# A change to a kernel

A Trainium2 kernel in raw Bass. Each change is traced through the code before it is run; then its result is given, and at the end why.

## The inputs

From the reference program:

~~~python
D_MODEL = 1024
BATCH = 1
SEQ = 256
DEPTH = 2
N_EVEN = (DEPTH + 1) // 2
N_ODD = DEPTH // 2
A_QK_DIM = 64
A_V_DIM = 2 * A_QK_DIM
A_WIDTH = D_MODEL // 2
A_HEADS = A_WIDTH // A_V_DIM
ROPE_DIM = A_QK_DIM // 4
ROPE_THETA = 500000.0
Q_BLOCK = 128
B_WIDTH = D_MODEL // 2
B_HEADS = 8
B_HEAD_DIM = B_WIDTH // B_HEADS
CONV_WIDTH = 4
LRU_C = 8.0
IN_WIDTH = 3 * A_WIDTH + 2 * B_WIDTH
POOL_WINDOWS = (2, 4, 8, 16)
POOL_GROUPS = len(POOL_WINDOWS)
POOL_GROUP_DIM = D_MODEL // POOL_GROUPS
FFN_DIM = 2816
N_EXPERTS = 8
TOP_K = 2
EXPERT_DIM = 3584
NORM_EPS = 1e-6
SUBLN_EPS = 1e-5
DEPTH_2 = 1
GRID_W = 64
CTX_LEN = 256
CHUNK = 64
F_TINY = 1e-30
DN_HEADS = 4
DN_DK = 128
DN_DV = 128
DN_QK = DN_HEADS * DN_DK
DN_V = DN_HEADS * DN_DV
CONV_K = 3
HG_HEADS = 4
HG_DK = 128
HG_DV = 128
HG_K = HG_HEADS * HG_DK
HG_V = HG_HEADS * HG_DV
N_GROUPS = 4
EXPERTS_PER_GROUP = 8
N_EXPERTS_2 = N_GROUPS * EXPERTS_PER_GROUP
TOP_K_IN_GROUP = 2
D_EXPERT = D_MODEL // 2
MOE_BLOCK = 128
def setup_inputs(seed=0):
    out = dict(first_inputs(seed))
    for name, value in second_inputs(seed + 1).items():
        if name != "x":
            out[name + "_2"] = value
    return out
def setup_inputs(seed=0):
    import zlib
    import numpy as np
    out = dict(_drawn_inputs(seed))
    spreads = {}
    factors = {'rg_ba': 8.0,
     'rg_bx': 8.0,
     'ctx_2': 4.888,
     'c_ctx_2': 8.0,
     'b_ada_2': 3.017,
     'g_mix_2': 8.0,
     'g_ffn_2': 5.401,
     'g_final_2': 7.408,
     'dn_norm_g_2': 8.0,
     'hg_norm_g_2': 8.0,
     'b_router_grp_2': 8.0,
     'b_router_exp_2': 35.772}
    for name, (base, spread) in spreads.items():
        noise = np.random.default_rng([zlib.crc32(name.encode()), seed]).standard_normal(out[name].shape)
        drawn = base * np.exp(spread * noise) if base else spread * noise
        out[name] = jnp.asarray(drawn.astype(out[name].dtype))
    for name, factor in factors.items():
        out[name] = (out[name] * factor).astype(out[name].dtype)
    return out
~~~

## The kernel

This version passes the check below. Parts that the changes do not touch are left out, as marked.

~~~python
import math
from contextlib import ExitStack
import numpy as np
import concourse.bass as bass
from concourse import mybir
F32 = mybir.dt.float32
ALU = mybir.AluOpType
ACT = mybir.ActivationFunctionType
AX = mybir.AxisListType
P = 128
D = 1024
KC = D // P
S = 256
NT = S // P
H = 4
EPS = 1e-6
SUB_EPS = 1e-5
FFN = 2816
E1, F1 = 8, 3584
E2, F2 = 32, 512
UW = 512
C1, C2 = 96, 64
NSLOT = 6
SLOT = 4096
LEVELS = (1, 2, 4, 8, 16, 32, 64)
BIG = 1.0e30
LN_TINY = 1e-30
C_ID, C_ONE, C_LE, C_GE, C_IOTA = 0, 128, 256, 384, 512
C_LVL = 640
N_CONST = C_LVL + 14 * 128
C1_ROT, C1_COS, C1_SIN, C1_MASK = 0, 128, 384, 640
N_CONST1 = 896
ROWS_A = [("ln_mix_even", 8), ("subln_g", 1), ("conv_w", 16), ("conv_b", 4), ("rg_ba", 4), ("rg_bx", 4),
          ("rg_lam", 4), ("ln_ffn_even", 8), ("ln_mix_odd", 8), ("ln_ffn_odd", 8)]
ROWS_B = [("c_2", 8), ("c_ctx_2", 8), ("b_ada_2", 48), ("g_mix_2", 8), ("g_ffn_2", 8), ("dn_conv_2", 36),
          ("dn_norm_g_2", 1), ("hg_lb_logits_2", 4), ("hg_norm_g_2", 1)]
def row_offsets(rows):
    at, out = 0, {}
    for name, n in rows:
        out[name] = (at, n)
        at += n
    return out, at
OFF_A, NA = row_offsets(ROWS_A)
OFF_B, NB = row_offsets(ROWS_B)
SHARED = {
# ... lines 46 to 105 left out
    s_, t_ = np.arange(S)[:, None], np.arange(S)[None, :]
# ... lines 107 to 110 left out
def build(nc, ins, out):
    ctx = ExitStack()
    with ctx:
        sems, count = {}, {}
        def sem(name):
            if name not in sems:
                sems[name] = ctx.enter_context(nc.semaphore(name))
            return sems[name]
# ... lines 119 to 128 left out
        def inc(name):
            if name not in shared:
                return sem(name)
            k = emitted[name] = emitted.get(name, 0) + 1
            group, value = place[name, k]
            emitted[group] = emitted.get(group, 0) + 1
            assert emitted[group] == value, (name, k)
            return sem(group)
        def at(name, value):
            if name not in shared:
                return sem(name), value
            group, total = place[name, value]
            return sem(group), total
        def sb(name, shape):
            return ctx.enter_context(nc.sbuf_tensor(name, shape, F32))
        ring = sb("ring", [P, NSLOT, SLOT])
# ... lines 145 to 153 left out
        NAR = 18700
        arena = sb("arena", [P, NAR])
        ps = ctx.enter_context(nc.psum_tensor("ps", [P, 8, 512], F32))
        def area(off, *dims):
            n = int(np.prod(dims))
            assert off + n <= NAR, (off, dims)
            v = arena[:, off:off + n]
            if len(dims) == 2:
                return v.rearrange("p (a b) -> p a b", a=dims[0])
            if len(dims) == 3:
                return v.rearrange("p (a b c) -> p a b c", a=dims[0], b=dims[1])
            if len(dims) == 4:
                return v.rearrange("p (a b c d) -> p a b c d", a=dims[0], b=dims[1], c=dims[2])
            return v
        taken = [0]
        def sm(*dims):
            n = int(np.prod(dims))
            o = taken[0]
            taken[0] += n
            assert taken[0] <= 640
            v = small[:, o:o + n]
            if len(dims) == 2:
                v = v.rearrange("p (a b) -> p a b", a=dims[0])
            if len(dims) == 3:
                v = v.rearrange("p (a b c) -> p a b c", a=dims[0], b=dims[1])
            return v
        flat = ps[:, :, :].rearrange("p b n -> p (b n)")
        def bank(b, *dims):
            v = ps[:, b, :]
            if len(dims) == 2:
                v = ps[:, b, 0:dims[0] * dims[1]].rearrange("p (a b) -> p a b", a=dims[0])
            return v
# ... lines 186 to 190 left out
        def level_mask(n, transposed):
            o = C_LVL + 256 * n + (P if transposed else 0)
            return table[:, o:o + P]
        def colA(name, i=0, n=1):
            o = OFF_A[name][0] + i
            return pA[:, o:o + n]
        def colB(name, i=0, n=1):
            o = OFF_B[name][0] + i
            return pB[:, o:o + n]
        def over(ap, n):
            shape = list(ap.shape)
            return ap[..., None].to_broadcast(shape + [n])
        def rep(ap, m):
            return ap[:, None, :].to_broadcast([P, m, ap.shape[-1]])
# ... lines 205 to 233 left out
        poolT = area(5120, KC, S)
        rw1 = area(17000, KC, E1)
        xnA = xn
        un_sg = area(2048, 3, P)
# ... lines 238 to 266 left out
        rounds_i = [ctx.enter_context(nc.sbuf_tensor("rounds%d" % i, [P, 1], mybir.dt.int32)) for i in range(2)]
# ... lines 268 to 290 left out
        WK = [[area(8192 + 4608 * d + 512 * i, H, P) for i in range(9)] for d in range(2)]
# ... lines 292 to 328 left out
        def cols(name, c0, n=512, k=KC):
            w = ins[name]
            if len(w.shape) == 3:
                w = w[0]
            return w[:, c0:c0 + n].rearrange("(k p) n -> p k n", p=P), k, n
        def rows(name, r0, k):
            w = ins[name]
            if len(w.shape) == 3:
                w = w[0]
            return w[r0:r0 + k * P, :].rearrange("(k p) n -> p k n", p=P), k, D
        plan = [("win%d" % i, *cols("w_in_even", 512 * i), done)
                for i, done in enumerate((("qk_proj", 2), ("qk_proj", 4), ("v_proj", 1), ("xb_proj", 1), ("gb_proj", 1)))]
        plan += [("ada%d" % i, *cols("w_ada_2", 512 * i), ("ada", i // 4 + 1)) for i in range(12)]
        plan += [("wout%d" % i, *cols("w_out_even", 512 * i), ("y_ready", i + 1)) for i in range(2)]
        FU = [(u * UW, min(UW, FFN - u * UW)) for u in range(-(-FFN // UW))]
        for u, (f0, n) in enumerate(FU):
            seen = (f0 + n) // P
            plan += [("fg%d" % u, *cols("ffn_wg", f0, n), ("gu_ready", seen)),
                     ("fu%d" % u, *cols("ffn_wu", f0, n), ("gu_ready", seen)),
                     ("fd%d" % u, *rows("ffn_wd", f0, n // P), ("down_done", seen))]
        plan += [("band", ins["k_band"].rearrange("(k p) g t -> p k (g t)", p=P), NT, 4 * S, ("pool_ready", 1))]
        plan += [("poolw", ins["pool_w"][0].rearrange("g (k p) n -> p (g k) n", p=P), 8, S, ("pool_y", 1))]
        while len(plan) % NSLOT:
            plan.append(("pad%d" % len(plan), None, 0, 0, ("down_done", 1)))
        M1 = len(plan)
        U1 = F1 // UW
        UNITS = E1 * U1
        number = {e[0]: i for i, e in enumerate(plan)}
        COL = {"k": 512, "v": 1024, "q": 0, "zd": 1536, "hq": 2064, "f0": 2576, "hi": 3600, "f1": 3088, "hz": 4112,
               "gd0": 4624, "gd1": 5136, "gh0": 5648, "gh1": 6160}
        READ = {"k": ("k_proj", 4), "v": ("v2_proj", 4), "q": ("q_proj", 1), "zd": ("zd_proj", 1), "hq": ("hq_proj", 1),
                "hi": ("hi_proj", 1), "f0": ("f_proj", 1), "f1": ("f_proj", 2), "hz": ("hz_proj", 1),
                "gd0": ("gate_proj", 1), "gd1": ("gate_proj", 2), "gh0": ("gate_proj", 3), "gh1": ("gate_proj", 4)}
        plan2 = [(n, *cols("w_in_2", c), READ[n]) for n, c in COL.items()]
        plan2 += [("brd", *rows("w_br_dn_2", 0, 4), ("br", 4)), ("brh", *rows("w_br_hg_2", 0, 4), ("br", 8))]
        plan2 += [("wo%d" % i, *cols("w_out_2", 512 * i), ("y2_ready", i + 1)) for i in range(2)]
        while len(plan2) % NSLOT:
            plan2.append(("padb%d" % len(plan2), None, 0, 0, ("y2_ready", 1)))
        P2 = M1 + 3 * UNITS
        M2 = P2 + len(plan2)
        number.update({e[0]: P2 + i for i, e in enumerate(plan2)})
        PAIRS = E2 // 2
        def entry(i):
            return plan[i] if i < M1 else plan2[i - P2]
        TILE = ((2, 3, 0, 1), (3, 2, 1, 0))
        def p1_count(s_, d, l):
            return 12 * s_ + 2 * (l - 1) + d + 1
        def aoff_count(s_, d, l):
            return 12 * s_ + 2 * (l - 1) + d + 1
        def tu_count(s_, d, l):
            return 14 * s_ + 2 * l + d + 1
        def permuted(ap):
            return ap.rearrange("p (r c) -> p c r", r=4)
        def slot(i, k, n):
            return ring[:, i % NSLOT, 0:k * n].rearrange("p (k n) -> p k n", k=k)
        block = ctx.enter_context(nc.Block())
        @block.sync
        def _(sp):
            def load(i, before):
                _, src, k, n, _ = entry(i)
                if before:
                    sp.wait_ge(*at(before[0], before[1]))
                if src is None:
                    sp.sem_inc(sem("loaded%d" % (i % NSLOT)), 16)
                else:
                    sp.dma_start(slot(i, k, n), src).then_inc(inc("loaded%d" % (i % NSLOT)), 16)
            def stream_units(x, R, first):
                def load(e, w, j, up, down):
                    for t, (name, k) in enumerate((("moe_wg", KC), ("moe_wu", KC), ("moe_wd", 4))):
                        s_ = 3 * (w % 2) + t
                        if up is None:
                            if first[s_]:
                                sp.wait_ge(*at(first[s_][0], first[s_][1]))
                        elif t < 2:
                            sp.wait_ge(*at("m1_up", up))
                        else:
                            sp.wait_ge(*at("m1_dn", down))
                        src = ins[name][0][e, :, j * UW:(j + 1) * UW] if t < 2 else ins[name][0][e, j * UW:(j + 1) * UW, :]
                        sp.dma_start(ring[:, s_, :].rearrange("p (k n) -> p k n", k=k), src.rearrange("(k p) n -> p k n", p=P))\
                            .then_inc(inc("%sloaded%d" % ("" if x == "m" else "x1_", s_)), 16)
                for w in range(2 * U1):
                    n = R * UNITS + w - 1
                    load(w // U1, w, w % U1, n if w >= 2 else None, n)
                with sp.Fori(1, E1 // 2) as p:
                    for w in range(2 * U1):
                        n = R * UNITS + 2 * U1 * p + w - 1
                        load(2 * p + w // U1, w, w % U1, n, n)
            def overflow_units():
                sp.wait_ge(*at("rounds1_ready", 1))
                rounds = sp.value_load(rounds_i[0][0:1, 0:1], min_val=1, max_val=8)
                with sp.If(rounds > 1):
                    sp.wait_ge(*at("m1_dn", UNITS))
                    with sp.Fori(1, rounds) as r:
                        stream_units("x", r, [None] * NSLOT)
                        sp.wait_ge(*at("m1_dn", r * UNITS + UNITS))
                        sp.sem_inc(sem("rounds_streamed"), 1)
            def stream_pairs(x, R, first):
                def load_pair(p, need):
                    for part, w in enumerate([ins[n][0] for n in ("w_exp_gate_2", "w_exp_up_2", "w_exp_down_2")]):
                        if part == 0 and need is not None:
                            sp.wait_ge(*at("m2_g", need))
                        if part == 1 and need is not None:
                            sp.wait_ge(*at("m2_u", need))
                        if part == 2 and need is not None:
                            sp.wait_ge(*at("m2_dn", need))
                        for j in range(2):
                            s_ = 3 * j + part
                            if first[s_] and need is None:
                                sp.wait_ge(*at(first[s_][0], first[s_][1]))
                            dst = ring[:, s_, :].rearrange("p (k n) -> p k n", k=KC if part < 2 else 4)
                            sp.dma_start(dst, w[2 * p + j, :, :].rearrange("(k p) n -> p k n", p=P))\
                                .then_inc(inc("%sloaded%d" % ("" if x == "m" else "x2_", s_)), 16)
                load_pair(0, None)
                with sp.Fori(1, PAIRS) as p:
                    load_pair(p, R + p)
            def overflow_pairs():
                sp.wait_ge(*at("rounds2_ready", 1))
                rounds = sp.value_load(rounds_i[1][0:1, 0:1], min_val=1, max_val=8)
                with sp.If(rounds > 1):
                    sp.wait_ge(*at("m2_dn", PAIRS))
                    with sp.Fori(1, rounds) as r:
                        stream_pairs("x", r * PAIRS, [None] * NSLOT)
                        sp.wait_ge(*at("m2_dn", r * PAIRS + PAIRS))
                        sp.sem_inc(sem("rounds_streamed"), 1)
            before = [None] * NSLOT
            for i in range(len(plan)):
                if i == 1:
                    sp.wait_ge(*at("rows_in", 16 * (len(ROWS_A) + len(ROWS_B))))
                    sp.wait_ge(*at("x_in", 16))
                    sp.wait_ge(*at("table_in", 16))
                load(i, before[i % NSLOT])
                before[i % NSLOT] = plan[i][4]
            stream_units("m", 0, before)
            overflow_units()
            before = [("m1_up", UNITS - 1), ("m1_up", UNITS - 1), ("m1_dn", UNITS - 1), ("m1_up", UNITS), ("m1_up", UNITS), ("m1_dn", UNITS)]
            for i in range(P2, M2):
                load(i, before[i % NSLOT])
                before[i % NSLOT] = entry(i)[4]
            stream_pairs("m", 0, before)
            overflow_pairs()
            sp.wait_ge(*at("result", 1))
            sp.dma_start(out[0].rearrange("(t p) d -> p t d", p=P), res[:, :, :]).then_inc(inc("out_stored"), 16)
            sp.wait_ge(*at("out_stored", 16))
        @block.tensor
        def _(pe):
            mm = nc.tensor.matmul
            def take(name):
                i = number[name]
                _, src, k, n, _ = entry(i)
                pe.wait_ge(*at("loaded%d" % (i % NSLOT), 16 * (i // NSLOT + 1)))
                return slot(i, k, n)
            def chain(outp, pairs):
                n = len(pairs)
                for i, (l, r) in enumerate(pairs):
                    last = mm(outp, l, r, start=(i == 0), stop=(i == n - 1))
                return last
            def ada(g):
# ... lines 486 to 497 left out
            def ada_cols(g):
                pe.wait_ge(*at("mod_row", g + 1))
                if g == 2:
                    pe.wait_ge(*at("mod_part", 1))
                for m in range(4):
                    last = nc.tensor.transpose(ps[:, (7, 4, 7)[g], m * P:(m + 1) * P], modrow[:, g % 2, m * P:(m + 1) * P], ident)
                last.then_inc(inc("ada_cols"), 1)
            def norm_T(i, x_at=None):
                pe.wait_ge(*at("xn_ready", (i if x_at is None else x_at) + 1))
                for c in range(KC):
                    for t in range(NT):
                        last = nc.tensor.transpose(ps[:, c // 2, (c % 2) * S + t * P:(c % 2) * S + (t + 1) * P],
                                                   xn[:, t, c * P:(c + 1) * P], ident)
                    if c % 2:
                        last.then_inc(inc("xnT_ready"), 1)
            def mlp_up(g, u, j, n, T, hsrc):
                if n >= 4:
                    pe.wait_ge(*at("act_ready", n - 3))
                chain(ps[:, n % 4, 0:T], [(g[:, k, j * P:(j + 1) * P], hsrc[:, k, :]) for k in range(KC)])
                last = chain(ps[:, n % 4, 256:256 + T], [(u[:, k, j * P:(j + 1) * P], hsrc[:, k, :]) for k in range(KC)])
                last.then_inc(inc("gu_ready"), 1)
                return last
            def units_round(x, R):
                ld = "" if x == "m" else "x1_"
                ld0 = M1 // NSLOT if x == "m" else (R - 1) * (UNITS // 2)
                G_ = E1 + 1
                def gather(g, b):
# ... lines 525 to 536 left out
                def scatter(k, b):
                    pe.wait_ge(*at("m1_y", R * E1 + k + 1))
                    pe.wait_ge(*at("m1_gcT", R * G_ + k + 1))
                    for t in range(NT):
                        for r in range(3):
                            for q in range(4):
                                last = mm(ps[:, 4 + q, t * S:(t + 1) * S], un_GcT[32 * q:32 * q + 32, 1 - b, 3 * t + r, :],
                                          ysb[32 * q:32 * q + 32, r * S:(r + 1) * S], start=(r == 0), stop=(r == 2))
                    last.then_inc(inc("m1_scat"), 1)
                def expert(e, b, n0, h0):
                    x_ = xgT[:, b, 0:KC * C1].rearrange("p (k c) -> p k c", k=KC)
                    def up(j):
                        w = b * U1 + j
                        par = w % 2
                        for s_ in (3 * par, 3 * par + 1):
                            pe.wait_ge(*at("%sloaded%d" % (ld, s_), (ld0 + h0 + w // 2) * 16 + 16))
                        gu = ring[:, 3 * par:3 * par + 2, :].rearrange("p m (k n) -> p m k n", k=KC)
                        for r in range(3):
                            for k in range(KC):
                                for q in range(4):
                                    last = mm(flat[32 * q:32 * q + 32, S * r:S * r + S], x_[:, k, 32 * r:32 * r + 32],
                                              gu[:, :, k, q * P:(q + 1) * P], start=(k == 0), stop=(k == KC - 1))
                        last.then_inc(inc("m1_up"), 1)
                    def turn(j):
                        pe.wait_ge(*at("m1_act", n0 + j + 1))
                        for r in range(3):
                            last = nc.tensor.transpose(ps[:, 2, r * P:(r + 1) * P], un_act[:, r, :], ident)
                        last.then_inc(inc("m1_T"), 1)
                    def down(j):
                        w = b * U1 + j
                        s_ = 3 * (w % 2) + 2
                        pe.wait_ge(*at("%sloaded%d" % (ld, s_), (ld0 + h0 + w // 2) * 16 + 16))
                        pe.wait_ge(*at("m1_aT", n0 + j + 1))
                        if j == 0:
                            pe.wait_ge(*at("m1_added", (R * G_ + e) * 2 + 2))
                        d_ = ring[:, s_, :].rearrange("p (k n) -> p k n", k=4)
                        for c in range(4):
                            for r in range(3):
                                for q in range(4):
                                    last = mm(flat[32 * q:32 * q + 32, 3 * 512 + S * r:3 * 512 + S * r + S], un_actT[:, c, r, :],
                                              d_[:, c, q * S:(q + 1) * S], start=(j == 0 and c == 0 and r != 1),
                                              stop=(j == U1 - 1 and c == 3), skip_group_check=True)
                        last.then_inc(inc("m1_dn"), 1)
                    pe.wait_ge(*at("m1_xg", R * G_ + e + 1))
                    up(0)
                    scatter(e, b)
                    turn(0)
                    for j in range(1, U1):
                        up(j)
                        down(j - 1)
                        turn(j)
                    gather(e + 1, 1 - b)
                    down(U1 - 1)
                gather(0, 0)
                with pe.Fori(0, E1 // 2) as p:
                    for b in range(2):
                        expert(2 * p + b, b, R * UNITS + 2 * U1 * p + U1 * b, U1 * p)
                scatter(E1, 0)
            def pairs_round(x, R):
                ld = "" if x == "m" else "x2_"
                ld0 = M2 // NSLOT if x == "m" else (R - 1) * PAIRS
                G_ = PAIRS + 1
                def weights(s_, k):
                    return ring[:, s_, :].rearrange("p (k n) -> p k n", k=k)
                def gather(g, b):
                    pe.wait_ge(*at("m2_G", R * G_ + g + 1))
                    if not isinstance(g, int):
                        pe.wait_ge(*at("m2_added", (R * G_ + g) * 2 - 1))
                    elif x == "x":
                        pe.wait_ge(*at("m2_added", (R * G_ + g) * 2))
                    for k in range(KC):
                        chain(ps[:, 2 + k // 4, (k % 4) * P:(k % 4 + 1) * P],
                              [(xnA[:, t, k * P:(k + 1) * P], m_G[:, t, :]) for t in range(NT)])
                    for t in range(NT):
                        last = nc.tensor.transpose(ps[:, 7, t * P:(t + 1) * P], m_Gc[:, t, :], ident)
                    last.then_inc(inc("m2_gath"), 1)
                def scatter(k, b):
                    pe.wait_ge(*at("m2_y", R * PAIRS + k + 1))
                    pe.wait_ge(*at("m2_gcT", R * G_ + k + 1))
                    for t in range(NT):
                        for c in range(2):
                            last = mm(ps[:, (6 if t == 0 else 4) + c, :], GcT[:, 1 - b, t, :], ysb[:, c * 512:(c + 1) * 512],
                                      start=True, stop=True)
                        last.then_inc(inc("m2_scat"), 1)
                def pair(p, b):
                    x_ = xgT[:, b, :].rearrange("p (k c) -> p k c", k=KC)
                    pe.wait_ge(*at("m2_xg", R * G_ + p + 1))
                    for part, name in ((0, "m2_g"), (1, "m2_u")):
                        for j in range(2):
                            pe.wait_ge(*at("%sloaded%d" % (ld, 3 * j + part), (ld0 + p) * 16 + 16))
                        for k in range(KC):
                            for j in range(2):
# ... lines 629 to 637 left out
                    for j in range(2):
                        pe.wait_ge(*at("%sloaded%d" % (ld, 3 * j + 2), (ld0 + p) * 16 + 16))
                    pe.wait_ge(*at("m2_aT", R * PAIRS + p + 1))
                    pe.wait_ge(*at("m2_added", (R * G_ + p) * 2 + 2))
# ... lines 642 to 652 left out
            def routed_pairs():
                pe.wait_ge(*at("sel2_ready", 1))
                E = E2
# ... lines 656 to 665 left out
            def routed_units():
                pe.wait_ge(*at("sel1_ready", 1))
                E = E1
                mm(ps[:, 7, 0:E], tri_le, seli[:, 0, 0:E], start=True, stop=True)
                chain(ps[:, 7, E:2 * E], [(ones, seli[:, 0, 0:E]), (tri_le, seli[:, 1, 0:E])])
                chain(ps[:, 7, 2 * E:3 * E], [(ones, seli[:, 0, 0:E]), (ones, seli[:, 1, 0:E])]).then_inc(inc("rank1_sum"), 1)
                pe.wait_ge(*at("rounds1_ready", 1))
                pe.sem_inc(sem("m1_y"), 1)
                units_round("m", 0)
                rounds = pe.value_load(rounds_i[0][0:1, 0:1], min_val=1, max_val=8)
                with pe.If(rounds > 1):
                    with pe.Fori(1, rounds) as r:
                        units_round("x", r)
# ... lines 679 to 860 left out
            for s_ in range(4):
# ... lines 862 to 879 left out
                for d in range(2):
                    n, b = 2 * s_ + d, 4 * d
                    A = WK[d][0]
# ... lines 883 to 966 left out
                        def tok(k):
                            if t < NT:
                                return hxp[:, k, t * P:(t + 1) * P]
                            return hT[:, k, t * P:(t + 1) * P]
# ... lines 971 to 1074 left out
        def _(ve):
            V = nc.vector
            def done(ins_, name="ve_step"):
                count[name] = count.get(name, 0) + 1
                ins_.then_inc(inc(name), 1)
                ve.wait_ge(*at(name, count[name]))
            def norm(i, src=res):
                ve.wait_ge(*at("sumsq", i + 1))
                done(V.tensor_scalar(ms, ss, 1.0 / D, EPS, ALU.mult, ALU.add), "ms_ready")
                ve.wait_ge(*at("rstd_ready", i + 1))
                for t in range(NT):
                    last = V.tensor_scalar(xn[:, t, :], src[:, t, :], rstd[:, t:t + 1], None, ALU.mult)
                done(last, "xn_ready")
            def norm_copy(i, gain):
                for b in range(4):
                    ve.wait_ge(*at("xnT_ready", 4 * nT[0] + b + 1))
                    last = V.tensor_tensor(hTx[:, 2 * b:2 * b + 2, :], bank(b, 2, S), over(gain[:, 2 * b:2 * b + 2], S), ALU.mult)
                nT[0] += 1
                done(last, "hT_ready")
            nT = [0]
            def norm_modulate(dst, gain, shift, name):
                for c in range(KC):
                    ve.wait_ge(*at("xnT_ready", 4 * nT[0] + c // 2 + 1))
                    last = V.tensor_scalar(dst[:, c, :], ps[:, c // 2, (c % 2) * S:(c % 2 + 1) * S], gain[:, c:c + 1],
                                           shift[:, c:c + 1], ALU.mult, ALU.add)
                nT[0] += 1
                done(last, name)
            def top(E, lg_, m, oh):
                done(V.tensor_reduce(m, lg_, AX.X, ALU.max))
                done(V.tensor_tensor(oh, lg_, over(m, E), ALU.is_equal))
                done(V.scalar_tensor_tensor(oh, oh, -64.0, iota[:, None, 0:E].to_broadcast([P, NT, E]), ALU.mult, ALU.add))
                done(V.tensor_reduce(i1_, oh, AX.X, ALU.min))
                done(V.tensor_tensor(oh, oh, over(i1_, E), ALU.is_equal))
# ... lines 1108 to 1137 left out
            def units_round(x, R, copy):
                G_ = E1 + 1
                def select(g):
                    for t in range(NT):
                        e = slice(g, g + 1) if isinstance(g, int) else bass.ds(g, 1)
                        V.tensor_scalar(m_G[:, t, 0:C1], iota[:, 0:C1], rank[:, t, e], None, ALU.is_equal)
                        spread = iota[:, 0:C1].rearrange("p (r s) -> p r s", r=3)[:, :, None, :].to_broadcast([P, 3, 4, 32])
                        last = V.tensor_scalar(un_Gc[:, t, :, :, :], spread, rank[:, t, e], comb[:, t, e], ALU.is_equal, ALU.mult)
                    last.then_inc(inc("m1_G"), 1)
                def gathered(g, b):
                    ve.wait_ge(*at("m1_gath", R * G_ + g + 1))
                    copy(xgT[:, b, 0:KC * C1].rearrange("p (k c) -> p k c", k=KC)).then_inc(inc("m1_xg"), 1)
                def add(k):
                    ve.wait_ge(*at("m1_scat", R * G_ + k + 1))
                    for t in range(NT):
                        a_ = res[:, t, :].rearrange("p (q n) -> p q n", q=4)
                        V.tensor_tensor(a_, a_, ps[:, 4:8, t * S:(t + 1) * S], ALU.add).then_inc(inc("m1_added"), 1)
                up_ = flat[:, 0:3 * S].rearrange("p (r m n) -> p r m n", r=3, m=2)[:, :, 1, :]
                select(0)
                gathered(0, 0)
                with ve.Fori(0, E1 // 2) as p:
                    for b in range(2):
                        e = 2 * p + b
                        n0 = R * UNITS + 2 * U1 * p + U1 * b
                        select(e + 1)
                        for j in range(U1):
                            ve.wait_ge(*at("m1_sg", n0 + j + 1))
                            V.tensor_tensor(un_act, un_sg, up_, ALU.mult).then_inc(inc("m1_act"), 1)
                            if j == 0:
                                add(e)
                        gathered(e + 1, 1 - b)
                add(E1)
            def routed_units(copy):
                units_round("m", 0, copy)
                ve.wait_ge(*at("m1_added", 2 * E1 + 2))
                rounds = ve.value_load(rounds_i[0][0:1, 0:1], min_val=1, max_val=8)
                with ve.If(rounds > 1):
                    with ve.Fori(1, rounds) as r:
                        V.tensor_scalar(rank[:, :, 0:E1 + 1], rank[:, :, 0:E1 + 1], -float(C1), None, ALU.add).then_inc(inc("x1_rank"), 1)
                        V.memset(ysb, 0.0).then_inc(inc("x1_rank"), 1)
                        ve.wait_ge(*at("x1_rank", 2 * r))
                        units_round("x", r, copy)
                        ve.wait_ge(*at("m1_added", (r + 1) * (2 * E1 + 2)))
                        ve.sem_inc(sem("rounds_added"), 1)
            def pairs_round(x, R, copy):
                G_ = PAIRS + 1
                def select(g):
                    for t in range(NT):
                        for j in range(2):
                            o, e = C2 * j, (slice(2 * g + j, 2 * g + j + 1) if isinstance(g, int) else bass.ds(2 * g + j, 1))
                            V.tensor_scalar(m_G[:, t, o:o + C2], iota[:, 0:C2], rank[:, t, e], None, ALU.is_equal)
                            last = V.tensor_scalar(m_Gc[:, t, o:o + C2], iota[:, 0:C2], rank[:, t, e], comb[:, t, e], ALU.is_equal, ALU.mult)
                    last.then_inc(inc("m2_G"), 1)
                def gathered(g, b):
                    ve.wait_ge(*at("m2_gath", R * G_ + g + 1))
                    copy(xgT[:, b, :].rearrange("p (k c) -> p k c", k=KC)).then_inc(inc("m2_xg"), 1)
                def add(k):
                    for t in range(NT):
                        ve.wait_ge(*at("m2_scat", (R * G_ + k) * 2 + t + 1))
                        a_ = facc[:, t, :].rearrange("p (c n) -> p c n", c=2)
                        o = 6 if t == 0 else 4
                        V.tensor_tensor(a_, a_, ps[:, o:o + 2, :], ALU.add).then_inc(inc("m2_added"), 1)
# ... lines 1200 to 1211 left out
            def routed_pairs(copy):
                pairs_round("m", 0, copy)
                ve.wait_ge(*at("m2_added", 2 * PAIRS + 2))
                rounds = ve.value_load(rounds_i[1][0:1, 0:1], min_val=1, max_val=8)
                with ve.If(rounds > 1):
                    with ve.Fori(1, rounds) as r:
                        V.tensor_scalar(rank[:, :, 0:E2 + 2], rank[:, :, 0:E2 + 2], -float(C2), None, ALU.add).then_inc(inc("x2_rank"), 1)
                        V.memset(ysb, 0.0).then_inc(inc("x2_rank"), 1)
                        ve.wait_ge(*at("x2_rank", 2 * r))
                        pairs_round("x", r, copy)
                        ve.wait_ge(*at("m2_added", (r + 1) * (2 * PAIRS + 2)))
                        ve.sem_inc(sem("rounds_added"), 1)
# ... lines 1224 to 1234 left out
            LAM_INIT = 0.8 - 0.6 * math.exp(-0.3 * 0)
# ... lines 1236 to 1266 left out
            def mod_part(g):
                ve.wait_ge(*at("ada_cols", g + 1))
                done(V.tensor_tensor(mod[:, 16 * g:16 * g + 16, :].rearrange("p (j m) v -> p j m v", j=4),
                                     ps[:, (7, 4, 7)[g], :].rearrange("p (m j c) -> p j m c", m=4, j=4)[:, :, :, 0:2],
                                     over(colB("b_ada_2", 16 * g, 16).rearrange("p (j m) -> p j m", j=4), 2), ALU.add), "mod_part")
# ... lines 1272 to 1334 left out
            NFC = FFN // P
# ... lines 1336 to 1372 left out
            def copy1(x_):
                C = C1
                for b in range(2):
                    last = V.tensor_tensor(x_[:, 4 * b:4 * b + 4, :], bank(5 + b, 4, C), over(gain[:, 4 * b:4 * b + 4], C), ALU.mult)
                return last
# ... lines 1378 to 1388 left out
            def conv(dst, c0, n):
                for m in range(4):
                    last = V.tensor_scalar(dst(m), xraw[:, m, 0:n, 0:S], colB("dn_conv_2", c0 + m), None, ALU.mult)
                done(last)
                for tap in (1, 2):
                    for m in range(4):
                        last = V.scalar_tensor_tensor(dst(m), xraw[:, m, 0:n, tap:tap + S], colB("dn_conv_2", 12 * tap + c0 + m),
                                                      dst(m), ALU.mult, ALU.add)
                    if tap == 1:
                        done(last)
                return last
            def halves(buf):
                return lambda m: buf[:, m, :].rearrange("p (a b) -> p a b", a=2)
# ... lines 1402 to 1435 left out
            for s_ in range(4):
                x_part = s_ >= 2
                for d in range(2):
# ... lines 1439 to 1443 left out
                    R = bank(b + 1, 4, P)
# ... lines 1445 to 1449 left out
                for d in range(2):
                    n, b, t = 2 * s_ + d, 4 * d, TILE[d][s_]
                    A, D_, DT = WK[d][0], WK[d][6], WK[d][8]
# ... lines 1453 to 1468 left out
                for l in range(1, len(LEVELS)):
                    for d in range(2):
                        T, U = WK[d][4], WK[d][5]
# ... lines 1472 to 1493 left out
            def gated(i, o_, g_, dst, src_of):
                ve.wait_ge(*at("rs_done", i + 1))
                done(V.scalar_tensor_tensor(rs, rs, g_, o_, ALU.mult, ALU.mult))
                ve.wait_ge(*at("z_silu", i + 1))
                done(V.tensor_tensor(dst, src_of(rs), src_of(zs), ALU.mult), "y_gated")
# ... lines 1499 to 1534 left out
                def mask(l):
                    n = 8 * d + l
                    ve.wait_ge(*at("att_ready", n + 1))
                    for t in range(NT):
                        pt = bank(4 + 2 * (l % 2) + t, 4, P)
                        if l == 0:
                            last = V.tensor_tensor(attT[:, t, :, :], pt, rep(ident, 4), ALU.mult)
                        else:
                            last = V.copy_predicated(attT[:, t, :, :], rep(level_mask(l - 1, d == 0).bitcast(mybir.dt.int32), 4), pt)
                    done(last, "att_masked")
# ... lines 1545 to 1551 left out
                    def half(v, side):
                        return v.rearrange("p h (n s b) -> p (h n) s b", s=2, b=b)[:, :, side, :]
                    def half_k(v, side):
                        return v.rearrange("p h (n s b) -> p h n s b", s=2, b=b)[:, :, :, side, :]
# ... lines 1556 to 1617 left out
            def copy2(x_):
                C = P
                for b in range(2):
                    for k in range(4):
                        c = 4 * b + k
                        last = V.tensor_scalar(x_[:, c, :], ps[:, 2 + b, k * C:(k + 1) * C], gM[:, c:c + 1],
                                               mod[:, 24 + c, 0:1], ALU.mult, ALU.add)
                return last
# ... lines 1626 to 1634 left out
        def _(ac):
            def act(*a, **k):
                return nc.scalar.activation(*a, **k)
            def done(ins_, name="ac_step"):
                count[name] = count.get(name, 0) + 1
                ins_.then_inc(inc(name), 1)
                ac.wait_ge(*at(name, count[name]))
            def norm(i, src=res, need=None):
                name, value = need or ("res_ready", i)
                ac.wait_ge(*at(name, value))
                for t in range(NT):
                    last = act(xn[:, t, :], src[:, t, :], ACT.Square, accum_out=ss[:, t:t + 1])
                done(last, "sumsq")
                ac.wait_ge(*at("ms_ready", i + 1))
                done(act(lnv, ms, ACT.Ln))
                done(act(rstd, lnv, ACT.Exp, scale=-0.5), "rstd_ready")
            def route(i):
                ac.wait_ge(*at("top%d_diff" % i, 1))
                done(act(e2_, dm, ACT.Exp), "top%d_exp" % i)
                ac.wait_ge(*at("rounds%d_ready" % i, 1))
            def units_round(x, R):
                G_ = E1 + 1
                def turned(g, b):
                    ac.wait_ge(*at("m1_gath", R * G_ + g + 1))
                    act(un_GcT[:, b, 0:4, :].rearrange("p i q -> p (i q)"), ps[:, 7, :], ACT.Copy)
                    ac.wait_ge(*at("m1_xg", R * G_ + g + 1))
                    act(un_GcT[:, b, 4:6, :], ps[:, 5:7, 4 * C1:512], ACT.Copy).then_inc(inc("m1_gcT"), 1)
                gate = flat[:, 0:3 * S].rearrange("p (r m n) -> p r m n", r=3, m=2)[:, :, 0, :]
                turned(0, 0)
                with ac.Fori(0, E1 // 2) as p:
                    for b in range(2):
                        e = 2 * p + b
                        n0 = R * UNITS + 2 * U1 * p + U1 * b
                        for j in range(U1):
                            ac.wait_ge(*at("m1_up", n0 + j + 1))
                            act(un_sg, gate, ACT.Silu).then_inc(inc("m1_sg"), 1)
                            ac.wait_ge(*at("m1_T", n0 + j + 1))
                            act(un_actT.rearrange("p c r s -> p r c s"), ps[:, 2, 0:3 * P].rearrange("p (r c s) -> p r c s", r=3, c=4), ACT.Copy)\
                                .then_inc(inc("m1_aT"), 1)
                        turned(e + 1, 1 - b)
                        ac.wait_ge(*at("m1_dn", n0 + U1))
                        act(ysb[:, 0:3 * S], flat[:, 3 * 512:3 * 512 + 3 * S], ACT.Copy).then_inc(inc("m1_y"), 1)
            def routed_units():
                units_round("m", 0)
                rounds = ac.value_load(rounds_i[0][0:1, 0:1], min_val=1, max_val=8)
                with ac.If(rounds > 1):
                    with ac.Fori(1, rounds) as r:
                        units_round("x", r)
            def pairs_round(x, R):
                G_ = PAIRS + 1
                def turned(g, b):
                    ac.wait_ge(*at("m2_gath", R * G_ + g + 1))
                    act(GcT[:, b, :, :], ps[:, 7, 0:NT * P].rearrange("p (t q) -> p t q", t=NT), ACT.Copy).then_inc(inc("m2_gcT"), 1)
                turned(0, 0)
                with ac.Fori(0, PAIRS // 2) as q:
                    for b in range(2):
                        p = 2 * q + b
                        n = R * PAIRS + p + 1
                        ac.wait_ge(*at("m2_g", n))
                        act(pr_sg, ps[:, 0, :], ACT.Silu).then_inc(inc("m2_sg"), 1)
                        ac.wait_ge(*at("m2_T", n))
                        act(pr_actT, ps[:, 0, :].rearrange("p (c q) -> p c q", c=4), ACT.Copy).then_inc(inc("m2_aT"), 1)
                        turned(p + 1, 1 - b)
                        ac.wait_ge(*at("m2_dn", n))
                        act(ysb.rearrange("p (c n) -> p c n", c=2), ps[:, 4:6, :], ACT.Copy).then_inc(inc("m2_y"), 1)
            def routed_pairs():
                pairs_round("m", 0)
                rounds = ac.value_load(rounds_i[1][0:1, 0:1], min_val=1, max_val=8)
                with ac.If(rounds > 1):
                    with ac.Fori(1, rounds) as r:
                        pairs_round("x", r)
            ac.dma_start(rowsA[OFF_A["ln_mix_even"][0]:8, :], ins["ln_mix_even"][0].rearrange("(r d) -> r d", d=P)).then_inc(inc("rows_in"), 16)
            for name, n in ROWS_A[1:]:
                o = OFF_A[name][0]
                v = ins[name][0]
                if len(v.shape) == 2:
                    v = v.rearrange("a b -> (a b)")
                ac.dma_start(rowsA[o:o + n, :], v.rearrange("(r d) -> r d", d=P)).then_inc(inc("rows_in"), 16)
            for name, n in ROWS_B:
                o = OFF_B[name][0]
                v = ins[name] if name == "c_ctx_2" else ins[name][0]
                if len(v.shape) == 2:
                    v = v.rearrange("a b -> (a b)")
# ... lines 1718 to 1733 left out
            def mod_rows(i0, i1):
                for i in range(i0, i1):
                    ac.wait_ge(*at("ada", i + 1))
                    if i >= 2:
                        ac.wait_ge(*at("ada_cols", i - 1))
                    act(modrow[:, i % 2, :], ps[:, 5 + i % 2, :], ACT.Copy).then_inc(inc("mod_row"), 1)
# ... lines 1740 to 1893 left out
        def _(po):
            G = nc.gpsimd
            po.dma_start(res[:, :, :], ins["x"][0].rearrange("(t p) d -> p t d", p=P)).then_inc(inc("x_in"), 16)
            po.dma_start(table[:, :], ins["k_table"]).then_inc(inc("table_in"), 16)
            po.dma_start(const1, ins["k_table1"]).then_inc(inc("table1_in"), 16)
            for i, name in enumerate(("lam_q1", "lam_q2", "lam_k1", "lam_k2")):
                po.dma_start(lamv[:, i, :], ins[name].to_broadcast([P, 64])).then_inc(inc("lam_in"), 16)
            po.wait_ge(*at("hT_ready", 1))
            G.memset(wgate, 0.0).then_inc(inc("wgate_zero"), 1)
            po.wait_ge(*at("wgate_zero", 1))
            for g, name in enumerate(("rg_wa", "rg_wx")):
                for h in range(8):
                    o = 64 * (h % 2)
                    po.dma_start(wgate[o:o + 64, g, h // 2, o:o + 64], ins[name][0, h]).then_inc(inc("wgate_in"), 16)
            po.wait_ge(*at("act_ready", 1))
            po.dma_start(cres, ins["ctx_2"][0].rearrange("(t p) d -> p t d", p=P)).then_inc(inc("ctx_in"), 16)
            po.dma_start(rw1, ins["router_w"][0].rearrange("(k p) e -> p k e", p=P)).then_inc(inc("router1_in"), 16)
            po.dma_start(brow, ins["pool_scale"].to_broadcast([P, D])).then_inc(inc("pool_scale_in"), 16)
            po.dma_start(fgrow, ins["final_g"][None, :].to_broadcast([P, D])).then_inc(inc("fgrow_in"), 16)
            po.dma_start(wba[:, :, :], ins["w_in_2"][0, :, 2048:2064].rearrange("(k p) n -> p k n", p=P)).then_inc(inc("wba_in"), 16)
            po.dma_start(alog, ins["dn_a_log_2"][0].rearrange("a b -> (a b)")[None, :].to_broadcast([P, 8])).then_inc(inc("dt_in"), 16)
            po.dma_start(dtb, ins["dn_dt_bias_2"][0].rearrange("a b -> (a b)")[None, :].to_broadcast([P, 8])).then_inc(inc("dt_in"), 16)
            po.wait_ge(*at("bg_ready", 1))
            po.wait_ge(*at("vTok_ready", 1))
# ... lines 1918 to 1957 left out
            with nc.allow_non_contiguous_dma(reason="router columns"):
                po.dma_start(wre[:, :, 0:4], ins["w_router_grp_2"][0].rearrange("(k p) n -> p k n", p=P)).then_inc(inc("router2_in"), 16)
                po.dma_start(wre[:, :, 4:36], ins["w_router_exp_2"][0].rearrange("(k p) n -> p k n", p=P)).then_inc(inc("router2_in"), 16)
            po.dma_start(brt[:, 0:4], ins["b_router_grp_2"].to_broadcast([P, 4])).then_inc(inc("router2_in"), 16)
            po.dma_start(brt[:, 4:36], ins["b_router_exp_2"].to_broadcast([P, 32])).then_inc(inc("router2_in"), 16)
            po.dma_start(glrow, ins["g_final_2"][None, :].to_broadcast([P, D])).then_inc(inc("glrow_in"), 16)
NAMES = ["x", "ln_mix_even", "w_in_even", "lam_q1", "lam_k1", "lam_q2", "lam_k2", "subln_g", "conv_w", "conv_b",
         "rg_wa", "rg_ba", "rg_wx", "rg_bx", "rg_lam", "w_out_even", "ln_ffn_even", "ffn_wg", "ffn_wu", "ffn_wd",
# ... lines 1966 to 1970 left out
def kernel(**inputs):
# ... lines 1972 to 1974 left out
    arrays, ins = {}, {}
    given = {name: inputs[name] for name in NAMES}
    given.update(constants())
    for name, a in given.items():
        a = np.ascontiguousarray(a)
        arrays["in_" + name] = a
        ins[name] = nc.dram_tensor("in_" + name, a.shape, mybir.dt.from_np(a.dtype), kind="ExternalInput").ap()
    out = nc.dram_tensor("out_0", (1, S, D), F32, kind="ExternalOutput").ap()
# ... lines 1983 to 1986 left out
~~~

## The check

Each version is built for the chip and then run in the instruction-level simulator with its race detector on. The run must end, and the outputs must be finite and agree with the reference within bounds. A version can fail by a data race, a semaphore race, a deadlock, NaN or inf, wrong values, a read of memory that it has not written, or a refusal by the build. The simulator fills memory that was never written with NaN and refuses most reads of bytes that still belong to an earlier tile. The race detector takes semaphore waits and drains, with what follows from them, as order. Queue order serves between TensorE's matmuls and transposes, except in the row-tile case below; on another engine it does not order a compute instruction's write after an earlier compute instruction's read, whatever the distance. It also counts as data races, when nothing orders them, two engines on one PSUM bank and 32-partition quadrant, reads included; two matmuls from different row tiles of one tiling mode into one bank and quadrant; and two Pool instructions in which different Q7 cores both read or both write the same 16 partitions, the cores being counted from each operand's start partition. A wait on an engine's compute instruction covers its earlier compute instructions. Most reads of SBUF or PSUM bytes last written under another tensor's name are refused, padding included.

## Change 1, to the kernel above

~~~diff
--- before.py
+++ after.py
@@ -371,6 +371,7 @@
         def entry(i):
             return plan[i] if i < M1 else plan2[i - P2]
         TILE = ((2, 3, 0, 1), (3, 2, 1, 0))
+        DOWN_FREE = (plan[-4][4], plan[-1][4])
         def p1_count(s_, d, l):
             return 12 * s_ + 2 * (l - 1) + d + 1
         def aoff_count(s_, d, l):
@@ -393,26 +394,21 @@
                 else:
                     sp.dma_start(slot(i, k, n), src).then_inc(inc("loaded%d" % (i % NSLOT)), 16)
             def stream_units(x, R, first):
-                def load(e, w, j, up, down):
-                    for t, (name, k) in enumerate((("moe_wg", KC), ("moe_wu", KC), ("moe_wd", 4))):
+                def load(e, w, j, up):
+                    for t, name in enumerate(("moe_wg", "moe_wu")):
                         s_ = 3 * (w % 2) + t
-                        if up is None:
-                            if first[s_]:
-                                sp.wait_ge(*at(first[s_][0], first[s_][1]))
-                        elif t < 2:
+                        if up is not None:
                             sp.wait_ge(*at("m1_up", up))
-                        else:
-                            sp.wait_ge(*at("m1_dn", down))
-                        src = ins[name][0][e, :, j * UW:(j + 1) * UW] if t < 2 else ins[name][0][e, j * UW:(j + 1) * UW, :]
-                        sp.dma_start(ring[:, s_, :].rearrange("p (k n) -> p k n", k=k), src.rearrange("(k p) n -> p k n", p=P))\
+                        elif first[s_]:
+                            sp.wait_ge(*at(first[s_][0], first[s_][1]))
+                        sp.dma_start(ring[:, s_, :].rearrange("p (k n) -> p k n", k=KC),
+                                     ins[name][0][e, :, j * UW:(j + 1) * UW].rearrange("(k p) n -> p k n", p=P))\
                             .then_inc(inc("%sloaded%d" % ("" if x == "m" else "x1_", s_)), 16)
                 for w in range(2 * U1):
-                    n = R * UNITS + w - 1
-                    load(w // U1, w, w % U1, n if w >= 2 else None, n)
+                    load(w // U1, w, w % U1, R * UNITS + w - 1 if w >= 2 else None)
                 with sp.Fori(1, E1 // 2) as p:
                     for w in range(2 * U1):
-                        n = R * UNITS + 2 * U1 * p + w - 1
-                        load(2 * p + w // U1, w, w % U1, n, n)
+                        load(2 * p + w // U1, w, w % U1, R * UNITS + 2 * U1 * p + w - 1)
             def overflow_units():
                 sp.wait_ge(*at("rounds1_ready", 1))
                 rounds = sp.value_load(rounds_i[0][0:1, 0:1], min_val=1, max_val=8)
@@ -458,6 +454,7 @@
                     sp.wait_ge(*at("table_in", 16))
                 load(i, before[i % NSLOT])
                 before[i % NSLOT] = plan[i][4]
+            before_down = (before[2], before[5])
             stream_units("m", 0, before)
             overflow_units()
             before = [("m1_up", UNITS - 1), ("m1_up", UNITS - 1), ("m1_dn", UNITS - 1), ("m1_up", UNITS), ("m1_up", UNITS), ("m1_dn", UNITS)]
@@ -1659,9 +1656,21 @@
                     act(un_GcT[:, b, 0:4, :].rearrange("p i q -> p (i q)"), ps[:, 7, :], ACT.Copy)
                     ac.wait_ge(*at("m1_xg", R * G_ + g + 1))
                     act(un_GcT[:, b, 4:6, :], ps[:, 5:7, 4 * C1:512], ACT.Copy).then_inc(inc("m1_gcT"), 1)
+                def down_weights(e, w):
+                    s_ = 3 * (w % 2) + 2
+                    ac.dma_start(ring[:, s_, :].rearrange("p (k n) -> p k n", k=4),
+                                 ins["moe_wd"][0][e, (w % U1) * UW:(w % U1 + 1) * UW, :].rearrange("(k p) n -> p k n", p=P))\
+                        .then_inc(inc("%sloaded%d" % ("" if x == "m" else "x1_", s_)), 16)
                 gate = flat[:, 0:3 * S].rearrange("p (r m n) -> p r m n", r=3, m=2)[:, :, 0, :]
+                for w in range(2):
+                    if x == "m":
+                        if DOWN_FREE[w]:
+                            ac.wait_ge(*at(*DOWN_FREE[w]))
+                    else:
+                        ac.wait_ge(*at("m1_dn", R * UNITS))
+                    down_weights(0, w)
                 turned(0, 0)
-                with ac.Fori(0, E1 // 2) as p:
+                def two(p, end):
                     for b in range(2):
                         e = 2 * p + b
                         n0 = R * UNITS + 2 * U1 * p + U1 * b
@@ -1671,9 +1680,20 @@
                             ac.wait_ge(*at("m1_T", n0 + j + 1))
                             act(un_actT.rearrange("p c r s -> p r c s"), ps[:, 2, 0:3 * P].rearrange("p (r c s) -> p r c s", r=3, c=4), ACT.Copy)\
                                 .then_inc(inc("m1_aT"), 1)
+                            if j >= 1:
+                                ac.wait_ge(*at("m1_dn", n0 + j))
+                                if j + 1 < U1:
+                                    down_weights(e, b * U1 + j + 1)
+                                elif b == 0:
+                                    down_weights(e + 1, U1)
+                                elif not end:
+                                    down_weights(e + 1, 0)
                         turned(e + 1, 1 - b)
                         ac.wait_ge(*at("m1_dn", n0 + U1))
                         act(ysb[:, 0:3 * S], flat[:, 3 * 512:3 * 512 + 3 * S], ACT.Copy).then_inc(inc("m1_y"), 1)
+                with ac.Fori(0, E1 // 2 - 1) as p:
+                    two(p, False)
+                two(E1 // 2 - 1, True)
             def routed_units():
                 units_round("m", 0)
                 rounds = ac.value_load(rounds_i[0][0:1, 0:1], min_val=1, max_val=8)
~~~

### Trace

1. The hunks, in order.
   - `DOWN_FREE = (plan[-4][4], plan[-1][4])` is added: two (semaphore, value) pairs, one each for ring slots 2 and 5.
   - In `stream_units`, SP now streams only `moe_wg` and `moe_wu` into slots 0, 1, 3, 4. The `moe_wd` DMA, its `first[2]`/`first[5]` waits and its `m1_dn` waits are gone.
   - `before_down` is added in the SP stream.
   - ACT `units_round` gains `down_weights(e, w)`, writing `ring` slot 3*(w%2)+2 and incrementing `loaded2`/`loaded5` (or `x1_loaded2`/`x1_loaded5`), with two initial loads.
   - The loop body becomes `two(p, end)`, with loads under `if j >= 1:`. The `Fori` runs 0 to E1//2-1 and a static `two(3, True)` follows.

2. Is `DOWN_FREE` the right pair? The plan has 5 + 12 + 2 = 19 entries, plus 18 for the six FFN units (2816/512 rounded up), plus `band` and `poolw`: 39, padded to 42. `plan[-4]` is entry 38, `poolw`, slot 38 % 6 = 2, pair ("pool_y", 1). `plan[-1]` is entry 41, a pad, slot 5, pair ("down_done", 1). These equal SP's `before[2]` and `before[5]` at that point. The indices are right.

3. Slot 5 last held entry 35, `fu5`, whose release is ("gu_ready", 22). SP waited for that at the pad. Does ACT's wait for `down_done` 1 alone leave the old readers of slot 5 uncovered? ACT reaches `routed_units` after the routing code, and its `route` has `ac.wait_ge(*at("rounds%d_ready" % i, 1))`. That router result depends on the FFN output, which needs all 22 blocks. The exact call site of `route` is left out; nothing printed shows an uncovered reader.

4. `before_down` is assigned and never read, so it has no effect. The operands of the new DMA are a ring slot in SBUF and a DRAM slice, both with (k p) blocking on the DRAM side: `ins["moe_wd"][0][e, ...]` is [512, 1024], viewed as [128, 4, 1024], and the slot is 4096 floats viewed as 4 by 1024. The shapes agree. The Trainium skill lists ACT as an HWDGE issuer of plain copies, so the engine is legal.

5. Initial semaphore values. Slot 2 and slot 5 each carry seven plan entries, hence 7*16 = 112 when the plan is over; the pad contributes its 16 through `sp.sem_inc`. ACT's first loads, w = 0 and w = 1, bring each to 128. PE's wait is `(ld0 + h0 + w // 2) * 16 + 16` with ld0 = 42//6 = 7: for w = 0 and w = 1 it is 128. Can another increment meet it? Reaching 128 needs both the pad's 16 and the DMA's 16, whichever comes first, so the wait has one meaning. This closes.

6. Order of waits inside one trip, j >= 1. PE runs `up(j)`, `down(j - 1)`, `turn(j)`. ACT waits for `m1_T` n0+j+1, copies to `un_actT`, then waits for `m1_dn` n0+j, which `down(j - 1)` supplies before `turn(j)`. That added wait cannot block by itself. The slot it frees is that of w = b*7+j-1, and the load goes to w = b*7+j+1, of the same parity. Reuse is guarded.

7. Which units are loaded? U1 = 3584/512 = 7. For p = 0, R = 0, round "m":
   - before the loop: w = 0 and w = 1;
   - b = 0: j = 1, 2, 3, 4, 5 load w = 2, 3, 4, 5, 6; j = 6 goes to `elif b == 0:` and loads `down_weights(e + 1, U1)`, w = 7;
   - b = 1: j = 0 loads nothing because of `if j >= 1:`; j = 1 loads b*U1+j+1 = 9; j = 2 loads 10; up to j = 5, which loads 13; j = 6 loads (e+1, 0).
   
   Is w = 8 loaded anywhere? It would belong after the `down` of w = 6, which is `m1_dn` n0+7 of b = 0. ACT waits for that value just before `act(ysb[:, 0:3 * S], ...)`, but no `down_weights` stands there. The lines between the two diff hunks are the `for j` line, the `m1_up` wait and the Silu; none issues a DMA. SP no longer streams `moe_wd`. So w = 8 is never loaded.

8. Count check: each expert issues six loads (five plus one) where seven units are consumed. Over eight experts that is 2 + 8*6 - 1 = 49 loads, against UNITS = 56. The shortfall begins at w = 8.

9. PE's view at w = 8, slot 2. Even loads so far are w = 0, 2, 4, 6, taking `loaded2` to 128, 144, 160, 176. In `down(1)` of b = 1, PE waits for (7 + 0 + 4)*16 + 16 = 192. Is a further 16 on its way from another load? The next slot-2 load is w = 10, issued by ACT at b = 1, j = 2, after `ac.wait_ge(*at("m1_T", n0 + 3))`. With n0 = 7 that is `m1_T` 10, from `turn(2)`, which PE issues only after `down(1)`. PE waits for ACT's DMA and ACT waits for PE's transpose: a closed cycle. SP cannot break it; its next loads wait on `m1_up` values PE has yet to reach.

10. Does slot 5 fail sooner? Odd loads are w = 1, 3, 5, 7: 128, 144, 160, 176. `down` at w = 7 needs (7 + 3)*16 + 16 = 176, which is present. So b = 0 and unit 7 complete, and the stop comes at unit 8 of the main round. This happens whatever the routing, since the main round always runs.

11. Remaining places. The last `two(E1 // 2 - 1, True)` suppresses the final prefetch; it is never reached. In round "x" the first loads wait for `m1_dn` R*UNITS, which covers the previous round's readers; the same missing load would stop that round too. SP's wait ("m1_dn", UNITS - 1) for plan2 slot 2 would fit unit 54, but it is not reached either.

12. Weighing. The missing load of the second unit of every expert after the first is certain on every schedule and leaves PE and ACT waiting on each other at unit 8. No race or bad read is shown before that point: slots 2 and 5 are guarded up to there, and the count wait stops PE before it reads stale weights. The forecast is a hang.

Verdict before the run: it deadlocks (chance of passing: 2 in 100).

### Result

The version deadlocked.

~~~text
DeadlockException: Deadlock detected!
simulate(): machine quiescent with 7 timeline(s) still parked — deadlock:
  Core 0: ACT waits for PE, PE waits for ACT.
  The program has branches, so an instruction said to be still to come may never run.
  Core 0: ACT is stuck at I-11782 (Activation, kernel.py:1634): m1_T (Sem153) is 9 and must be >= 10. PE I-1966 (Matmult, kernel.py:560) adds 1 on each pass of its loop, and PE is stuck in that loop at I-3384; 27 more instructions would add to it.
  Core 0: PE is stuck at I-3384 (EventSemaphore, just before kernel.py:573): loaded2 (Sem105) is 176 and must be >= 192. ACT I-11688 (DMACopy, kernel.py:1661) adds 16 on each pass of its loop, and ACT is stuck in that loop at I-11782; 15 more instructions would add to it.
  Core 0: SP is stuck at I-182 (DMACopy, kernel.py:404): m1_up (Sem113) is 10 and must be >= 11. PE I-1932 (Matmult, kernel.py:554) adds 1 on each pass of its loop, and PE is stuck in that loop at I-3384; 27 more instructions would add to it.
  Core 0: PL is stuck at I-12939 (EventSemaphore, just before kernel.py:1947): ve_deltanet (Sem159) is 0 and must be >= 10. DVE I-10026 (TensorCopy, kernel.py:1401) would add 1, but comes 127 instructions after I-9753, where DVE is stuck; 12 more instructions would add to it.
  Core 0: DVE is stuck at I-9753 (TensorTensor, kernel.py:1162): m1_sg (Sem204) is 10 and must be >= 11. ACT I-11670 (Activation, kernel.py:1634) adds 1 on each pass of its loop, and ACT is stuck in that loop at I-11782; 55 more instructions would add to it.
~~~

## Trying a fix

Steps 7 and 9 found this: `loaded2` stands at 176 because unit 8 has no load, while ACT waits for `m1_T` 10. The same slip drops w = 1 of the next trip after b = 1. Both loads belong behind the `m1_dn` wait for n0 + U1.

~~~diff
--- before.py
+++ after.py
@@ -1692,4 +1692,6 @@
                         ac.wait_ge(*at("m1_dn", n0 + U1))
                         act(ysb[:, 0:3 * S], flat[:, 3 * 512:3 * 512 + 3 * S], ACT.Copy).then_inc(inc("m1_y"), 1)
+                        if b == 0 or not end:
+                            down_weights(e + 1, U1 + 1 if b == 0 else 1)
                 with ac.Fori(0, E1 // 2 - 1) as p:
                     two(p, False)
~~~

Each slot is refilled after the `m1_dn` of its last reader: w = 8 goes to slot 2 after w = 6, and w = 1 to slot 5 after w = 13. The loads become 2 + 8*7 - 2 = 56, so slots 2 and 5 each end at 35*16 = 560, as plan2 expects. The remaining risk is a fault beyond unit 8 that the hang hid, likely small because the later SP waits still match the unit counts. Chance of passing: 90 in 100.

The patched version passed the check.

The run confirms that the two boundary loads close the hang and that, in the simulator, no later fault shows; the patched version was not run on a chip. The patch cures the fault: ACT keeps the `moe_wd` stream, and no wait is added. In ACT's order the boundary loads stand behind the copy to `ysb`; straight after the wait for `m1_dn` n0 + U1 would serve too.

## Why change 1 failed

The deciding rule is the code's own counting waits: each unit that PE consumes needs one load of its slot, issued before ACT waits on PE's later work. Before the change, SP's `load` issued all three weights for every `w in range(2 * U1)`, so no unit could lack its `moe_wd`. A chip would hang too: the Trainium skill (Debugging Trainium Hangs) names unsatisfiable semaphore waits as a cause. Not run there.

The trace in hindsight. The forecast was right, and for the right cause. Steps 7 and 9 decided it, and the count in step 8 holds.

Step 5 is false in part: "Reaching 128 needs both the pad's 16 and the DMA's 16" fits slot 5 only. The pads are entries 39, 40 and 41, in slots 3, 4 and 5; slot 2's seventh entry is `poolw`, a DMA whose use ACT awaits through `pool_y`.

Step 3 leans on the left-out call site of `route`; the patched version keeps that wait and passes the check, which settles the doubt for the simulator.

To carry over. When a weight stream moves from one queue to another as prefetches inside the consumer loop, count loads against units over a whole trip and at each expert's boundary. A prefetch two units ahead needs two loads that cross into the next expert, and a guard such as `if j >= 1:` can drop one.
